# A change to a kernel

A Trainium2 kernel in Tile. Each change is traced through the code before it is run; then its result is given, and at the end why.

## The inputs

From the reference program:

~~~python
D_MODEL = 1024
BATCH = 1
SEQ = 256
DEPTH = 2
D_FF = 2816
D_POOL = 256
POOL_WINDOWS = (2, 4, 8, 16)
POOL_GROUP = D_POOL // len(POOL_WINDOWS)
D_CONV = 256
CONV_WIDTH = 3
NA_HEADS = 8
NA_HEAD_DIM = 64
D_NA = NA_HEADS * NA_HEAD_DIM
D_MIX = D_POOL + D_CONV + D_NA
GRID_W = 64
NA_ROWS = 8
NA_COLS = 16
D_IN = D_POOL + 3 * D_CONV + 3 * D_NA
ALPHA = (2.0 * DEPTH) ** 0.25
BETA = (8.0 * DEPTH) ** -0.25
LN_EPS = 1e-5
NEG_INF = -1e30
N_MEM = 256
N_BRANCH = 3
NORM_EPS = 1e-6
MLA_HEADS = 8
MLA_NOPE = 64
MLA_ROPE = 32
MLA_V = 64
MLA_Q_RANK = 256
MLA_KV_RANK = 128
ROPE_THETA = 10000.0
Q_BLOCK = 128
MLA_W = MLA_HEADS * MLA_V
GLA_HEADS = 4
GLA_DK = 64
GLA_DV = 128
GLA_GATE_RANK = 16
GLA_GATE_NORM = 16.0
GLA_CHUNK = 64
GLA_W = GLA_HEADS * GLA_DV
RWKV_HEADS = 8
RWKV_N = 64
RWKV_DECAY_RANK = 64
RWKV_ICLR_RANK = 64
RWKV_GATE_RANK = 160
RWKV_GN_EPS = 64e-5
RWKV_W = RWKV_HEADS * RWKV_N
RWKV_COLS = 3 * RWKV_W + RWKV_DECAY_RANK + RWKV_ICLR_RANK + RWKV_GATE_RANK
def setup_inputs(seed=0):
    out = dict(first_inputs(seed))
    for name, value in second_inputs(seed + 1).items():
        if name != "x":
            out[name + "_2"] = value
    return out
def setup_inputs(seed=0):
    import zlib
    import numpy as np
    out = dict(_drawn_inputs(seed))
    spreads = {}
    factors = {'rpb': 8.0,
     'mla_q_norm_2': 5.692,
     'mla_kv_norm_2': 3.02,
     'rwkv_ln_b_2': 14.844,
     'gla_norm_2': 3.162,
     'rwkv_w_decay_2': 4.166,
     'rwkv_a0_2': 3.785,
     'rwkv_k_k_2': 3.687,
     'rwkv_k_a_2': 3.153,
     'rwkv_ln_w_2': 3.571}
    for name, (base, spread) in spreads.items():
        noise = np.random.default_rng([zlib.crc32(name.encode()), seed]).standard_normal(out[name].shape)
        drawn = base * np.exp(spread * noise) if base else spread * noise
        out[name] = __import__('jax').numpy.asarray(drawn.astype(out[name].dtype))
    for name, factor in factors.items():
        out[name] = (out[name] * factor).astype(out[name].dtype)
    return out
~~~

## The kernel

This version passes the check below. Parts that the changes do not touch are left out, as marked.

~~~python
import itertools
import math
from contextlib import ExitStack
import concourse.bass as bass
import concourse.tile as tile
from concourse import mybir
from concourse.masks import make_identity
F32 = mybir.dt.float32
F32R = mybir.dt.float32r
U8 = mybir.dt.uint8
I32 = mybir.dt.int32
AF = mybir.ActivationFunctionType
ALU = mybir.AluOpType
AX = mybir.AxisListType
P = 128
S = 256
D = 1024
L = 2
FF = 2816
NFC = 11
ALPHA = (2.0 * L) ** 0.25
POOL_WINDOWS = (2, 4, 8, 16)
NA_SLOTS = (0, 2, 1, 3, 4, 6, 5, 7)
# ... lines 24 to 30 stand in the diff
GN_EPS = 64e-5
DECAY = math.exp(-0.5)
TWO_PI = 2.0 * math.pi
GLA_LEVELS = (64, 32, 16, 8, 4, 2, 1)
class Split:
    def __init__(self, pool, tag, nk):
        self.hi = []
        self.lo = []
        for k in range(0, nk, 4):
            n = min(4, nk - k)
            self.hi.append(pool.tile([P, n, S], F32R, tag=tag, name="sp_hi"))
            self.lo.append(pool.tile([P, n, S], F32R, tag=tag, name="sp_lo"))
    def h(self, k, c=slice(0, S)):
        return self.hi[k // 4][:, k % 4, c]
    def l(self, k, c=slice(0, S)):
        return self.lo[k // 4][:, k % 4, c]
def tok(t):
    return slice(t * P, (t + 1) * P)
class Gen:
    def __init__(self, ctx, tc, A, out):
        self.tc = tc
        self.nc = tc.nc
        self.A = A
        self.out = out
        self.phase = lambda n, bufs, side="left": tc.tile_pool(name=n, bufs=bufs, side=side, reuse_waits="tile")
        pool = lambda n, **k: ctx.enter_context(tc.tile_pool(name=n, **k))
        self.const = pool("const", bufs=1)
        self.raw = pool("raw", bufs=4)
        self.wgt = pool("wgt", bufs=5)
# ... lines 60 to 66 left out
        self.ident = self.const.tile([P, P], F32, tag="ident", name="ident")
# ... lines 68 to 78 left out
    def ring(self, key, banks):
        self.rings[key] = itertools.cycle(banks)
# ... lines 81 to 84 left out
    def bank(self, key="mm", name="acc"):
        i = next(self.rings[key])
        return self.psum.tile([P, 512], F32, tag=f"b{i}", name=name)
    def trbank(self, name="tr"):
        return self.bank("tr", name)
    def pg(self, shape, dt=F32, name="pg"):
        return self.page.tile(shape, dt, tag="pg", name=name)
    def small(self, n, name="s"):
        return self.sm.tile([P, n], F32, tag=f"s{n}", name=name, bufs=6)
    def load(self, src, lo=True):
        nc = self.nc
        n = src.shape[-1]
        w = self.raw.tile([P, n], F32, tag="raw", name="w_raw")
        nc.sync.dma_start(out=w, in_=src)
        wh = self.wgt.tile([P, n], F32R, tag="wh", name="w_hi")
        nc.scalar.activation(out=wh, in_=w, func=AF.Copy)
        if not lo:
            return wh, None
        wl = self.wgt.tile([P, n], F32R, tag="wl", name="w_lo")
        nc.vector.tensor_tensor(out=wl, in0=w, in1=wh, op=ALU.subtract)
        return wh, wl
    def mm3(self, out, ah, al, bh, bl, start, stop):
        mm = self.nc.tensor.matmul
        mm(out, lhsT=ah, rhs=bh, start=start, stop=False)
        mm(out, lhsT=ah, rhs=bl, start=False, stop=False)
        mm(out, lhsT=al, rhs=bh, start=False, stop=stop)
    def split_from(self, ps, hi, lo):
        self.nc.scalar.activation(out=hi, in_=ps, func=AF.Copy)
        self.nc.vector.tensor_tensor(out=lo, in0=ps, in1=hi, op=ALU.subtract)
# ... lines 114 to 141 left out
        acc = [[None, None], [None, None]]
# ... lines 143 to 194 left out
            def h(k, c):
                return hs[k // 2][:, 0, k % 2, c]
            @staticmethod
            def l(k, c):
                return hs[k // 2][:, 1, k % 2, c]
        self.rowsplit_gemm(H, lambda k: dn[k * P : (k + 1) * P, :], 2 * NFC, post)
    def ln_post(self, c, eps, g, b, xs, g2=None):
# ... lines 202 to 232 left out
    def block1(self, layers=L, stages=3 * L, chain=True):
        A = self.A
        nc = self.nc
        xs = Split(self.px, "px", 8)
# ... lines 237 to 285 left out
        acc = [self.bank(), self.bank()]
# ... lines 287 to 298 left out
    def mixer1(self, l, xs):
        A = self.A
# ... lines 301 to 309 left out
        kT = self.pg([P, 4, S], name="kT")
        def keep(dst):
            def f(m0, acc):
                nc.scalar.copy(out=dst[:, m0 : m0 + 2], in_=acc.rearrange("p (i s) -> p i s", i=2))
            return f
# ... lines 315 to 363 left out
                    pT = self.sm.tile([P, 4, P], F32, tag="hf", name="pT", bufs=HF)
# ... lines 365 to 374 left out
            o = self.sm.tile([P, 512], F32, tag="hf", name="o", bufs=HF)
# ... lines 376 to 385 left out
        acc = self.bank()
# ... lines 387 to 405 left out
        gbT = self.sm.tile([P, 2, S], F32, tag="hf", name="gbT", bufs=HF)
        nc.scalar.copy(out=gbT, in_=gb.rearrange("p (m s) -> p m s", m=2))
# ... lines 408 to 410 left out
        rc = self.sm.tile([P, 2, S], F32, tag="hf", name="rc", bufs=HF)
        nc.sync.dma_start(out=rc, in_=A["pool_rc"])
        bd = self.sm.tile([P, 2, P], F32, tag="hf", name="bd", bufs=HF)
        nc.sync.dma_start(out=bd, in_=A["pool_bd"][l])
        pT = self.sm.tile([P, 2, S], F32, tag="hf", name="poolT", bufs=HF)
# ... lines 416 to 452 left out
        yc = self.sm.tile([P, 2, S], F32, tag="hf", name="ycT", bufs=HF)
# ... lines 454 to 465 left out
    def setup2(self):
        nc = self.nc
        A = self.A
        c = self.const.tile([P, CF_N], F32, tag="cf", name="cf")
        nc.scalar.dma_start(out=c, in_=A["cf"])
        self.cf = lambda n: c[:, CF[n][0] : CF[n][0] + CF[n][1]]
        u = self.const.tile([P, CU_N], U8, tag="cu", name="cu")
        ur = self.raw.tile([P, CU_N], F32, tag="raw", name="cu_raw")
# ... lines 474 to 492 left out
        c2 = 507.0 / 2.0**18
# ... lines 494 to 502 left out
        self.cs = self.const.tile([P, S], F32, tag="cs", name="cs")
        v.tensor_scalar(out=self.cs, in0=a, scalar1=self.cf("sign"), scalar2=None, op0=ALU.mult)
        v.memset(self.cs[0:64, :], 1.0)
    def hf(self, shape, dt=F32, name="hf"):
        return self.sm.tile(shape, dt, tag="hf", name=name, bufs=HF)
    def sumsq(self, src, acc, scale=1.0):
        n = src.shape[-1]
        j = self.hf([P, n], name="sq")
        self.nc.scalar.activation(out=j, in_=src, func=AF.Square, scale=scale, accum_out=acc)
    def pow_half(self, v, n, mul, add, name="rstd"):
        nc = self.nc
        a = self.small(n, "ve")
        nc.vector.tensor_scalar(out=a, in0=v, scalar1=mul, scalar2=add, op0=ALU.mult, op1=ALU.add)
        r = self.small(n, name)
        nc.gpsimd.tensor_tensor(out=r, in0=a, in1=self.mhalf[:, :n], op=ALU.pow)
        return r
# ... lines 519 to 530 left out
    def rms_post(self, scale, res, g, g2, xs, spill=None):
# ... lines 532 to 557 left out
    def block2(self, layers=L, stages=4 * L, xs=None):
        A = self.A
        nc = self.nc
        tc = self.tc
        done = 0
# ... lines 563 to 571 left out
                    spill = [self.dr.tile([P, D], F32, tag=f"xs{t}", name="xs") for t in range(2)]
# ... lines 573 to 605 left out
    def ws(self, out, w, base, width, m, xs, nk):
        per = w[0][0].shape[-1] // width
        for k in range(nk):
            wh, wl = w[k // per]
            o = (k % per) * width + base
            self.mm3(out, wh[:, o : o + m], wl[:, o : o + m], xs.h(k), xs.l(k), k == 0, k == nk - 1)
    def shift(self, z, acc, mu, omu):
        nc = self.nc
        nc.scalar.activation(out=z, in_=acc, func=AF.Copy, scale=omu)
        nc.vector.scalar_tensor_tensor(
            out=z[:, 1:S], in0=acc[:, 0 : S - 1], scalar=mu, in1=z[:, 1:S], op0=ALU.mult, op1=ALU.add
        )
# ... lines 618 to 620 left out
        live = [[start, gen, prio, None] for gen, prio, start in threads]
# ... lines 622 to 644 left out
    def done(self, name):
        self.fresh.append(name)
    def mixer2(self, l, xs, ph):
# ... lines 648 to 655 stand in the diff
        rp = inner.enter_context(self.phase("rp", 1, "right"))
        self.mt = lambda shape, tag, bufs=1, dt=F32, name=None: mp.tile(shape, dt, tag=tag, name=name or tag, bufs=bufs)
        self.wk = lambda shape, name, dt=F32: mp.tile(shape, dt, tag="wk", name=name, bufs=WK)
# ... lines 659 to 664 stand in the diff
        self.run([
# ... lines 666 to 683 left out
    def rw_prep(self):
        A = self.A
        nc = self.nc
        V, SC, PE = nc.vector, nc.scalar, nc.tensor
        rt, l, xs, cf = self.rt, self.l, self.xs2, self.cf
        rv = self.rv = rt([P, 31], "rv")
        nc.scalar.dma_start(out=rv, in_=A["rv"][l])
        omu = rt([P, 15], "omu")
        V.tensor_scalar(out=omu, in0=rv[:, 0:15], scalar1=-1.0, scalar2=1.0, op0=ALU.mult, op1=ALU.add)
        ha = rt([P, 8], "ha")
        V.tensor_scalar(out=ha[:, 0:4], in0=rv[:, 15:19], scalar1=0.5, scalar2=None, op0=ALU.mult)
# ... lines 695 to 767 stand in the diff
            SC.activation(out=tha, in_=acc[:, S : 2 * S], func=AF.Tanh, scale=0.5, bias=ha[:, j : j + 1])
            lh = rt([P, 2, P], "tmp", 6, dt=F32R)
            ll = rt([P, 2, P], "tmp", 6, dt=F32R)
            SC.activation(out=lh, in_=c3(th), func=AF.Copy, bias=1.0)
            V.scalar_tensor_tensor(
                out=ll, in0=c3(th), scalar=1.0, in1=lh.bitcast(F32), op0=ALU.add, op1=ALU.subtract
            )
            yield 2.5
            acc = self.bank("rp")
            for c in range(2):
                PE.matmul(acc[:, c * S : (c + 1) * S], lhsT=lh[:, c], rhs=self.tri, start=True, stop=False)
                PE.matmul(acc[:, c * S : (c + 1) * S], lhsT=ll[:, c], rhs=self.tri, start=False, stop=True)
# ... lines 780 to 786 stand in the diff
            V.tensor_tensor(out=f[:, 1:2], in0=f[:, 0:1], in1=AR[:, 0, 1, P - 1 : P], op=ALU.mult)
# ... lines 788 to 798 stand in the diff
            BK = rt([P, 2, 2, P], "BK", 2)
            V.tensor_tensor(out=BK[:, :, 0], in0=c3(b1), in1=EI, op=ALU.mult)
# ... lines 801 to 831 left out
        def finish(j):
            yield f"rc{j}"
            Y, Vn, bon = self.Y.pop(j)
            rw = W.pop(j)
            G = self.bank("rp")
# ... lines 837 to 843 stand in the diff
                V.bn_stats(out=st[:, i], in_=Y[:, i * 64 : (i + 1) * 64])
            for i in range(4):
                V.bn_aggr(out=mv[:, i], in_=st[:, i])
            ve = rt([P, 4], "ve")
            V.tensor_scalar(out=ve, in0=mv[:, :, 1], scalar1=GN_EPS, scalar2=None, op0=ALU.add)
# ... lines 849 to 886 left out
    def rw_chain(self):
        nc = self.nc
        V, SC, PE = nc.vector, nc.scalar, nc.tensor
        rt, cf, cu = self.rt, self.cf, self.cu
        X = XT = None
        for j in range(4):
            yield f"rp{j}"
            AR, BK, Vn, Bn, bon, f = self.pairs.pop(j)
            MT = self.MT
            for c in range(2):
                for e in range(2):
# ... lines 898 to 905 left out
                    V.copy_predicated(
# ... lines 907 to 953 stand in the diff
            for c in range(2):
                rb, ub = acc[:, 3 * P * c : 3 * P * c + P], acc[:, P : 2 * P]
                if c:
                    PE.matmul(rb, lhsT=AR[:, 1, 0, :], rhs=Sb, start=True, stop=False)
                for e in range(2):
                    h = slice(e * 64, e * 64 + 64)
                    PE.matmul(rb[:, h], lhsT=MT[e][:, c, 2, :], rhs=Vn[:, c, h], start=c == 0, stop=c == 0 or e == 1)
                rh = rt([P, P], "rh")
# ... lines 962 to 968 stand in the diff
                if c:
                    PE.matmul(yc, lhsT=AR[:, 1, 1, :], rhs=Sb, start=True, stop=False)
                for e in range(2):
                    h = slice(c * P + e * 64, c * P + e * 64 + 64)
                    hv = slice(e * 64, e * 64 + 64)
# ... lines 974 to 990 left out
    def attn2(self):
        yield from self.mla()
        yield from self.gla()
    def mla(self):
        A = self.A
# ... lines 996 to 1032 stand in the diff
            kq = self.wk([P, 2, 2, S], "mla_kq")
            wh, wl = self.load(A["mla_kq"][l, g])
            nc.gpsimd.tensor_copy(kq[64:128, 0], self.krot[64:128, :].unsqueeze(1).to_broadcast([64, 2, S]))
# ... lines 1036 to 1055 left out
            for t in range(2):
# ... lines 1057 to 1075 left out
                rs = self.small(2, "rs2")
                V.reciprocal(rs, sm)
                res.append((s, rs))
                yield 2.0
            return res
        def values(g, res):
            ob = self.bank()
            o = self.hf([P, 2, P], name="mla_o")
            for t in range(2):
                s, rs = res[t]
                nt = t + 1
                tr = self.trbank()
                for h in range(2):
                    for k in range(nt):
                        PE.transpose(
                            tr[:, (h * nt + k) * P : (h * nt + k + 1) * P], s[:, h, k * P : (k + 1) * P], self.ident
                        )
                pT = self.hf([P, 2 * nt, P], name="mla_pT")
                SC.copy(out=pT, in_=tr[:, 0 : 2 * nt * P].rearrange("p (a q) -> p a q", a=2 * nt))
                for h in range(2):
                    for k in range(nt):
                        PE.matmul(
                            ob[:, t * P + h * 64 : t * P + h * 64 + 64], lhsT=pT[:, h * nt + k],
                            rhs=vn[:, k, (2 * g + h) * 64 : (2 * g + h) * 64 + 64], start=k == 0, stop=k == nt - 1,
                        )
                V.tensor_tensor(
                    out=o[:, t].rearrange("p (h d) -> p h d", h=2),
                    in0=ob[:, t * P : (t + 1) * P].rearrange("p (h d) -> p h d", h=2),
                    in1=rs.unsqueeze(2).to_broadcast([P, 2, 64]), op=ALU.mult,
                )
                yield 2.5
            tr = self.trbank()
            for t in range(2):
                PE.transpose(tr[:, t * P : (t + 1) * P], o[:, t], self.ident)
            self.split_from(tr[:, 0:S], oa.h(g), oa.l(g))
            yield 1.0
# ... lines 1112 to 1118 left out
        self.oa = oa
        self.done("oa")
        yield 0.5
    def gla(self):
        A = self.A
        nc = self.nc
# ... lines 1125 to 1147 stand in the diff
        V.scalar_tensor_tensor(out=e, in0=zs, scalar=-1.0, in1=zs, op0=ALU.mult, op1=ALU.min)
        SC.activation(out=e, in_=e, func=AF.Exp)
        SC.activation(out=e, in_=e, func=AF.Ln, bias=1.0)
        V.scalar_tensor_tensor(out=e, in0=zs, scalar=0.0, in1=e, op0=ALU.min, op1=ALU.subtract)
# ... lines 1152 to 1156 left out
        for dst, o, n in ((R, 0, 1024), (R1, 1024, 512)):
            raw = self.raw.tile([P, n], F32, tag="raw", name="gla_raw")
# ... lines 1159 to 1162 left out
        V.tensor_tensor(out=qk, in0=gqT, in1=kT, op=ALU.mult)
        acc = self.bank()
        for t in range(2):
            for j in range(2):
                PE.matmul(
                    acc[:, 4 * t + 2 * j : 4 * t + 2 * j + 2], lhsT=qk[:, j, tok(t)], rhs=cf("sel2"), start=True, stop=True
                )
        dk = self.small(8, "dk")
# ... lines 1171 to 1177 stand in the diff
            for half in range(2):
                rhs = R[:, 0:512] if half == 0 else (R[:, 512:1024] if t == 0 else R1)
                acc = self.bank()
                lc = slice(j * P, (j + 1) * P)
                PE.matmul(acc, lhsT=lah[:, t, lc], rhs=rhs, start=True, stop=False)
                PE.matmul(acc, lhsT=lal[:, t, lc], rhs=rhs, start=False, stop=True)
                SC.activation(
                    out=E[:, 4 * half : 4 * half + 4], in_=acc.rearrange("p (a t) -> p a t", a=4), func=AF.Exp,
                    scale=1.0 / 16.0,
# ... lines 1187 to 1227 left out
        for t in range(2):
# ... lines 1229 to 1258 left out
            if t == 0:
                yield "boa"
                ob = self.oT()
            self.transpose_split(o, ob, 0, t, 4)
            yield 6.0
        self.ob = ob
        self.done("ob")
        yield 0.5
    def fill2(self):
        A = self.A
# ... lines 1269 to 1316 stand in the diff
        acc = [self.bank("ff"), self.bank("ff")]
        for u, src in enumerate(units):
            wh, wl = self.load(src)
            for t in range(2):
                for kk in range(kpu):
                    k = u * kpu + kk
                    s = slice(kk * width, (kk + 1) * width)
                    self.mm3(
                        acc[t][:, :width], xs.h(k, tok(t)), xs.l(k, tok(t)), wh[:, s], wl[:, s], k == 0, k == 7
                    )
            yield DTF
        for t in range(2):
            consume(t, acc[t])
    def branch(self, i, n, os):
        nc = self.nc
        c = slice(n * 512, (n + 1) * 512)
        acc = [self.bank("ff"), self.bank("ff")]
        for u in range(2):
            wh, wl = self.load(self.A["w_branch"][self.l, i, n, u])
            for t in range(2):
                for kk in range(2):
                    k = 2 * u + kk
                    s = slice(kk * 512, (kk + 1) * 512)
                    self.mm3(acc[t], os.h(k, tok(t)), os.l(k, tok(t)), wh[:, s], wl[:, s], k == 0, k == 3)
            yield DTF
        for t in range(2):
            m = self.merged[t][:, c]
# ... lines 1344 to 1350 stand in the diff
        A = self.A
        nc = self.nc
        tc = self.tc
        V, SC, PE = nc.vector, nc.scalar, nc.tensor
# ... lines 1355 to 1367 left out
        kT = [mp.tile([P, 4, S], F32, tag="kT", name="kT", bufs=2) for _ in range(2)]
        qT = [mp.tile([P, 4, S], F32, tag="qT", name="qT", bufs=2) for _ in range(2)]
        vn = [mp.tile([P, D], F32, tag="vn", name="vn", bufs=2) for _ in range(2)]
        def keep(dst):
            def f(m0, acc):
                SC.copy(out=dst[:, m0 : m0 + 2], in_=acc.rearrange("p (i s) -> p i s", i=2))
            return f
# ... lines 1375 to 1378 left out
        pT = [mp.tile([P, 4, S], F32, tag="pT", name="pT", bufs=2) for _ in range(2)]
# ... lines 1380 to 1415 left out
        os = Split_of(op, "oT", 8, 4)
# ... lines 1417 to 1447 left out
def pack_chunks(w, width=512):
    import numpy as np
    *lead, k, n = w.shape
    kpu = 1024 // width
    a = w.reshape(*lead, k // (P * kpu), kpu, P, n // width, width)
    nl = len(lead)
    a = a.transpose(*range(nl), nl + 3, nl + 0, nl + 2, nl + 1, nl + 4)
    return np.ascontiguousarray(a).reshape(*lead, n // width, k // (P * kpu), P, kpu * width)
def layouts(inp):
# ... lines 1457 to 1475 left out
    cs = np.clip(c - 8, 0, 64 - 16)
# ... lines 1477 to 1504 left out
    o["ffn_out2"] = inp["w_ffn_out_2"]
    sizes = (256, 128, 32, 256, 256, 512, 512, 16, 512, 512, 512, 64, 64, 160, 3072)
    cq, ckv, kr, gq, gk, gv, gg, ga, zr, zk, zv, xw, xa, xg, gl = np.split(inp["w_in_2"], np.cumsum(sizes)[:-1], axis=2)
    zero16 = np.zeros((L, D, 16), f)
# ... lines 1509 to 1516 stand in the diff
    o["winF"] = pack_chunks(gg)[:, 0]
    o["winG"] = pack_chunks(gl)
    g = np.concatenate([inp["mla_q_norm_2"], inp["mla_kv_norm_2"]], axis=1)
    o["mla_g"] = g
    q = inp["mla_w_uq_2"].reshape(L, 256, 8, 96)
    q = np.concatenate([q, q[..., 80:96], q[..., 64:80]], axis=3).reshape(L, 256, 1024)
    q = pack_units(q, 256, 2)[:, :, 0]
    kv = inp["mla_w_ukv_2"].reshape(L, 128, 8, 128)
# ... lines 1525 to 1547 stand in the diff
    o["rw_ln"] = np.ascontiguousarray(ln.transpose(0, 2, 1, 3))
    wb = inp["w_branch_2"].reshape(L, 3, 512, D)
    o["w_branch"] = pack_chunks(wb)
    o["w_out2"] = inp["w_out_2"]
# ... lines 1552 to 1576 left out
    dup = np.zeros((P, 64))
# ... lines 1578 to 1585 left out
    lev = []
# ... lines 1587 to 1631 left out
        xs = g.block1()
        g.block2(xs=xs)
# ... lines 1634 to 1636 left out
~~~

## The check

Each version is built for the chip and then run in the instruction-level simulator with its race detector on. The run must end, and the outputs must be finite and agree with the reference within bounds. A version can fail by a data race, a semaphore race, a deadlock, NaN or inf, wrong values, a read of memory that it has not written, or a refusal by the build. The simulator fills memory that was never written with NaN and refuses most reads of bytes that still belong to an earlier tile. Tile gives a tile its slot at its first write; tiles of one tag take their slots in the order in which the code first writes them, while other ready work may be reordered; a deadlock over slots is found when the kernel is built.

## Change 1, to the kernel above

~~~diff
--- before.py
+++ after.py
@@ -24,7 +24,7 @@
 SKEW = 3
 HF = 6
 WK = 7
-DTF = 6.0
+DTF = 4.0
 T0F = 0.0
 PR = (300, 200, 100, 0)
 NORM_EPS = 1e-6
@@ -648,8 +648,8 @@
         nc = self.nc
         self.ring("ch", (4, 5))
         self.ring("rp", (2,))
-        self.ring("ff", (3, 6))
-        self.ring("mm", (0, 1, 7))
+        self.ring("ff", (3, 6, 7))
+        self.ring("mm", (0, 1))
         self.rings["tr"] = self.rings["mm"]
         inner = ExitStack()
         mp = ph.enter_context(self.phase("mp", 1, "right"))
@@ -659,6 +659,9 @@
         self.rt = lambda shape, tag, bufs=1, dt=F32: rp.tile(shape, dt, tag=tag, name=tag, bufs=bufs)
         self.l = l
         self.xs2 = xs
+        self.pairs = {}
+        self.Y = {}
+        self.z = {}
         self.merged = [self.mt([P, D], "merged", 2) for _ in range(2)]
         self.oc = Split_of(mp, "oc", 4, 2)
         self.oT = lambda: Split_of(mp, "oT", 4, 2)
@@ -695,73 +698,37 @@
         V.tensor_scalar(out=ha[:, 4:8], in0=rv[:, 23:27], scalar1=0.5, scalar2=None, op0=ALU.mult)
         cka = rt([P, 4], "cka")
         V.tensor_scalar(out=cka, in0=rv[:, 23:27], scalar1=-0.5, scalar2=1.0, op0=ALU.mult, op1=ALU.add)
-        wC = [self.load(A["winC"][l, u]) for u in range(4)]
-        acc = self.bank("rp")
-        self.ws(acc[:, 0:S], wC, 0, 512, P, xs, 8)
-        self.ws(acc[:, S : 2 * S], wC, 128, 512, P, xs, 8)
-        zwa = rt([P, S], "zwa")
-        self.shift(zwa, acc[:, 0:S], rv[:, 12:13], omu[:, 12:13])
-        sg0 = rt([P, S], "sg0")
-        self.shift(sg0, acc[:, S : 2 * S], rv[:, 13:14], omu[:, 13:14])
-        twx = rt([65, S], "twx")
-        V.memset(twx[64:65, :], 1.0)
-        SC.activation(out=twx[0:64, :], in_=zwa[0:64, :], func=AF.Tanh)
-        yield 8.0
-        acc = self.bank("ch")
-        misc = acc[:, 0:S]
-        self.ws(misc, wC, 256, 512, P, xs, 8)
-        self.ws(acc[:, S : 2 * S], wC, 384, 512, P, xs, 8)
-        af = self.af = self.mt([64, S], "af")
-        V.memset(af[0:32, :], 1.0)
-        SC.copy(out=af[0:16, :], in_=misc[0:16, :])
-        kz = self.hf([P, S], name="kz")
-        V.tensor_tensor(out=kz[64:128, :], in0=misc[64:128, :], in1=self.cs[64:128, :], op=ALU.mult)
-        sg1 = af
-        self.shift(sg1[32:64, :], misc[32:64, :], rv[32:64, 14:15], omu[32:64, 14:15])
-        self.gqT = self.mt([P, 2, S], "gqT")
-        SC.activation(out=self.gqT[:, 0], in_=acc[:, S : 2 * S], func=AF.Copy, scale=0.125)
-        kb = self.bank("ch")
-        PE.matmul(kb[64:128, 0:S], lhsT=cf("dup")[64:128, :], rhs=kz[64:128, :], start=True, stop=True)
-        self.krot = self.mt([P, S], "krot")
-        SC.copy(out=self.krot[64:128, :], in_=kb[64:128, 0:S])
+        self.omu = omu
+        self.done("rv")
+        yield 0.1
+        yield "vec"
+        zwa, sg0, sg1 = self.zwa, self.sg0, self.af
+        SC.activation(out=zwa[64:128, :], in_=zwa[64:128, :], func=AF.Tanh)
         for s in (sg0, sg1[32:64, :]):
             SC.activation(out=s, in_=s, func=AF.Tanh, scale=0.5)
             V.tensor_scalar(out=s, in0=s, scalar1=1.0, scalar2=None, op0=ALU.add)
-        self.done("misc")
-        yield 8.0
         MT = self.MT = [rt([P, 2, 4, P], f"MT{e}") for e in range(2)]
         for e in range(2):
             nc.gpsimd.memset(MT[e], 0.0)
-        self.pairs = {}
-        self.Y = {}
         tmp = lambda name: rt([P, S], "tmp", 6)
         c3 = lambda a: a.rearrange("p (c t) -> p c t", c=2)
         KS = -0.5 * DECAY
         W = {}
         def prep(j):
-            w = [self.load(A["winD"][l, j, u]) for u in range(4)]
             rw = W[j] = rt([P, 3, P], "rw", 2)
             nc.scalar.dma_start(out=rw, in_=A["rw_w"][l, j])
-            z = []
-            acc = self.bank("rp")
-            for i in range(2):
-                a = acc[:, i * S : (i + 1) * S]
-                self.ws(a, w, i * P, 384, P, xs, 8)
-                zt = rt([P, S], "z", 3)
-                self.shift(zt, a, rv[:, 4 * i + j : 4 * i + j + 1], omu[:, 4 * i + j : 4 * i + j + 1])
-                z.append(zt)
-                yield 3.0
-            zr, zk = z
+            yield f"z{j}"
+            zr, zk, zv = self.z.pop(j)
             kk = tmp("kk")
             V.tensor_scalar(out=kk, in0=zk, scalar1=rv[:, 19 + j : 20 + j], scalar2=None, op0=ALU.mult)
             sq = tmp("sq")
             V.tensor_tensor(out=sq, in0=kk, in1=kk, op=ALU.mult)
             acc = self.bank("rp")
             for t in range(2):
-                PE.matmul(
-                    acc[:, t * P : (t + 1) * P], lhsT=twx[0:65, tok(t)], rhs=rw[0:65, 0, :], start=True, stop=True
-                )
-            PE.matmul(acc[:, S : 2 * S], lhsT=rw[64:128, 1, :], rhs=zwa[64:128, :], start=True, stop=True)
+                o = acc[:, t * P : (t + 1) * P]
+                PE.matmul(o, lhsT=zwa[64:128, tok(t)], rhs=rw[64:128, 0, :], start=True, stop=False)
+                PE.matmul(o, lhsT=self.af[0:1, tok(t)], rhs=rw[0:1, 0, :], start=False, stop=True)
+            PE.matmul(acc[:, S : 2 * S], lhsT=rw[0:64, 1, :], rhs=zwa[0:64, :], start=True, stop=True)
             th = tmp("th")
             SC.activation(out=th, in_=acc[:, 0:S], func=AF.Tanh, scale=0.5)
             tha = tmp("tha")
@@ -780,7 +747,7 @@
             a4 = acc.rearrange("p (c k t) -> p c k t", c=2, k=2)
             AR = rt([P, 2, 2, P], "AR", 2)
             SC.activation(out=AR, in_=a4, func=AF.Exp, scale=KS)
-            EI = rt([P, 2, P], "EI")
+            EI = tmp("EI").rearrange("p (c t) -> p c t", c=2)
             SC.activation(out=EI, in_=a4[:, :, 1, :], func=AF.Exp, scale=-KS)
             f = rt([P, 2], "f", 2)
             V.reciprocal(f[:, 0:1], AR[:, 1, 0, 0:1])
@@ -788,11 +755,8 @@
             yield 2.5
             acc = self.bank("rp")
             PE.matmul(acc[:, 0:S], lhsT=cf("blk2"), rhs=sq, start=True, stop=True)
-            self.ws(acc[:, S : 2 * S], w, 2 * P, 384, P, xs, 8)
             V.tensor_scalar(out=sq, in0=acc[:, 0:S], scalar1=2e-24, scalar2=None, op0=ALU.max)
             V.reciprocal(sq, sq)
-            zv = rt([P, S], "z", 3)
-            self.shift(zv, acc[:, S : 2 * S], rv[:, 8 + j : 9 + j], omu[:, 8 + j : 9 + j])
             b1 = tmp("b1")
             V.scalar_tensor_tensor(out=b1, in0=tha, scalar=1.0, in1=kk, op0=ALU.add, op1=ALU.mult)
             V.tensor_tensor(out=b1, in0=b1, in1=sq, op=ALU.mult)
@@ -837,7 +801,7 @@
             for t in range(2):
                 g = G[:, t * P : (t + 1) * P]
                 PE.matmul(g, lhsT=sg0[:, tok(t)], rhs=rw[:, 2, :], start=True, stop=False)
-                PE.matmul(g, lhsT=sg1[32:64, tok(t)], rhs=rw[32:64, 1, :], start=False, stop=True)
+                PE.matmul(g, lhsT=sg1[32:64, tok(t)], rhs=rw[32:64, 0, :], start=False, stop=True)
             st = rt([P, 4, 6], "st")
             mv = rt([P, 4, 2], "mv")
             for i in range(4):
@@ -907,47 +871,41 @@
                         MT[e][:, c], cu("rw").rearrange("p (k t) -> p k t", k=4), b.rearrange("p (k t) -> p k t", k=4)
                     )
                 yield 2.0
-            X = [rt([P, 2, P], f"X{e}") for e in range(2)]
-            XT = [rt([P, 2, P], f"XT{e}") for e in range(2)]
-            b = [self.bank("ch"), self.bank("ch")]
-            bc = lambda a, n: a.unsqueeze(1).to_broadcast([P, 2, n])
-            c2 = lambda a: a.rearrange("p (c t) -> p c t", c=2)
+            X = rt([P, 4, P], "X")
+            XT = rt([P, 4, P], "XT")
+            bw = self.bank("ch")
+            bt = self.bank("ch")
+            m4 = lambda a: a.rearrange("p (m t) -> p m t", m=4)
+            bc = lambda a, n: a.unsqueeze(1).to_broadcast([P, 4, n])
             for e in range(2):
-                V.tensor_tensor(out=XT[e], in0=MT[e][:, :, 0, :], in1=bc(cf("low1"), P), op=ALU.mult)
-                V.tensor_tensor(out=XT[e], in0=bc(self.ident, P), in1=XT[e], op=ALU.subtract)
-                for c in range(2):
-                    PE.transpose(b[e][:, S + c * P : S + (c + 1) * P], XT[e][:, c], self.ident)
-                SC.copy(out=X[e], in_=c2(b[e][:, S : 2 * S]))
-            yield 1.5
+                xe = XT[:, 2 * e : 2 * e + 2]
+                V.tensor_tensor(out=xe, in0=MT[e][:, :, 0, :], in1=bc(cf("low1"), P)[:, 0:2], op=ALU.mult)
+            V.tensor_tensor(out=XT, in0=bc(self.ident, P), in1=XT, op=ALU.subtract)
+            for m in range(4):
+                PE.transpose(bt[:, m * P : (m + 1) * P], XT[:, m], self.ident)
+            SC.copy(out=X, in_=m4(bt))
+            yield 2.5
             for i, s in enumerate((2, 4, 8, 16, 32, 64)):
                 right = lambda a: a.rearrange("p (n two s) -> p n two s", two=2, s=s)[:, :, 1, :]
-                Ym = []
-                for e in range(2):
-                    for c in range(2):
-                        PE.matmul(
-                            b[e][:, c * 64 : c * 64 + 64], lhsT=MT[e][:, c, 0, :], rhs=right(X[e][:, c]),
-                            start=True, stop=True,
-                        )
-                    y = rt([P, 2, 64], f"Ym{e}")
-                    V.tensor_tensor(
-                        out=y, in0=c2(b[e][:, 0:P]), in1=bc(cf("lev")[:, 64 * i : 64 * i + 64], 64), op=ALU.mult
-                    )
-                    Ym.append(y)
-                    if i:
-                        for c in range(2):
-                            PE.transpose(b[e][:, S + c * P : S + (c + 1) * P], X[e][:, c], self.ident)
-                        SC.copy(out=XT[e], in_=c2(b[e][:, S : 2 * S]))
-                for e in range(2):
-                    for c in range(2):
-                        PE.matmul(
-                            b[e][:, P + c * 64 : P + c * 64 + 64], lhsT=XT[e][:, c, :], rhs=Ym[e][:, c, :],
-                            start=True, stop=True,
-                        )
-                    xr = right(X[e].rearrange("p c t -> p (c t)"))
-                    V.tensor_tensor(
-                        out=xr, in0=xr, in1=b[e][:, P : 2 * P].rearrange("p (n s) -> p n s", s=s), op=ALU.subtract
-                    )
-                yield 2.5
+                for m in range(4):
+                    PE.matmul(
+                        bw[:, m * 64 : m * 64 + 64], lhsT=MT[m // 2][:, m % 2, 0, :], rhs=right(X[:, m]),
+                        start=True, stop=True,
+                    )
+                if i:
+                    for m in range(4):
+                        PE.transpose(bt[:, m * P : (m + 1) * P], X[:, m], self.ident)
+                Ym = rt([P, 4, 64], "Ym")
+                V.tensor_tensor(out=Ym, in0=m4(bw[:, 0:S]), in1=bc(cf("lev")[:, 64 * i : 64 * i + 64], 64), op=ALU.mult)
+                if i:
+                    SC.copy(out=XT, in_=m4(bt))
+                for m in range(4):
+                    PE.matmul(bw[:, S + m * 64 : S + m * 64 + 64], lhsT=XT[:, m], rhs=Ym[:, m], start=True, stop=True)
+                xr = right(X.rearrange("p m t -> p (m t)"))
+                V.tensor_tensor(
+                    out=xr, in0=xr, in1=bw[:, S : 2 * S].rearrange("p (n s) -> p n s", s=s), op=ALU.subtract
+                )
+                yield 3.0
             Y = self.bank("ch", "Y")
             acc = self.bank("ch")
             Sb = None
@@ -962,7 +920,7 @@
                 SC.copy(out=rh, in_=rb)
                 for e in range(2):
                     h = slice(e * 64, e * 64 + 64)
-                    PE.matmul(ub[:, h], lhsT=X[e][:, c, :], rhs=rh[:, h], start=True, stop=True)
+                    PE.matmul(ub[:, h], lhsT=X[:, 2 * e + c], rhs=rh[:, h], start=True, stop=True)
                 nu = rt([P, P], "nu")
                 SC.activation(out=nu, in_=ub, func=AF.Copy, scale=-1.0)
                 yc = Y[:, c * P : (c + 1) * P]
@@ -996,37 +954,14 @@
         nc = self.nc
         V, SC, PE = nc.vector, nc.scalar, nc.tensor
         cf, l, xs = self.cf, self.l, self.xs2
-        cn = [self.wk([P, 3, S], "cn", F32R) for _ in range(2)]
-        gq = self.hf([P, 384], name="gq")
-        nc.scalar.dma_start(out=gq, in_=A["mla_g"][l : l + 1, :].partition_broadcast(P))
-        wB = [self.load(A["winB"][l, u]) for u in range(4)]
-        for t in range(2):
-            acc = self.bank()
-            for k in range(8):
-                wh, wl = wB[k // 2]
-                s = slice((k % 2) * 384, (k % 2) * 384 + 384)
-                self.mm3(acc[:, :384], xs.h(k, tok(t)), xs.l(k, tok(t)), wh[:, s], wl[:, s], k == 0, k == 7)
-            ss = self.small(2, "ss2")
-            self.sumsq(acc[:, 0:256], ss[:, 0:1], 1.0 / 16.0)
-            self.sumsq(acc[:, 256:384], ss[:, 1:2], 128.0**-0.5)
-            r = self.pow_half(ss, 2, 1.0, NORM_EPS)
-            cq = self.hf([P, 384], name="cq")
-            for i, s in enumerate((slice(0, 256), slice(256, 384))):
-                V.scalar_tensor_tensor(
-                    out=cq[:, s], in0=acc[:, s], scalar=r[:, i : i + 1], in1=gq[:, s], op0=ALU.mult, op1=ALU.mult
-                )
-            tr = self.trbank()
-            for i in range(3):
-                PE.transpose(tr[:, i * P : (i + 1) * P], cq[:, i * P : (i + 1) * P], self.ident)
-            self.split_from(tr[:, 0:384].rearrange("p (n f) -> p n f", n=3), cn[0][:, :, tok(t)], cn[1][:, :, tok(t)])
-            yield 8.0
+        yield "cn"
+        cn = self.cn
         wv, wvl = self.load(A["mla_v"][l])
         vn = self.wk([P, 2, 512], "mla_v")
         for t in range(2):
             acc = self.bank()
             self.mm3(acc, cn[0][:, 2, tok(t)], cn[1][:, 2, tok(t)], wv, wvl, True, True)
             SC.copy(out=vn[:, t], in_=acc)
-        yield "misc"
         oa = self.oT()
         sc = 96.0**-0.5
         def scores(g):
@@ -1125,23 +1060,13 @@
         V, SC, PE = nc.vector, nc.scalar, nc.tensor
         cf, cu, l, xs = self.cf, self.cu, self.l, self.xs2
         gqT, af = self.gqT, self.af
-        w = [self.load(A["winE"][l, u]) for u in range(4)]
-        acc = self.bank()
-        for m in range(2):
-            self.ws(acc[:, m * S : (m + 1) * S], w, m * P, 384, P, xs, 8)
-        SC.activation(out=gqT[:, 1], in_=acc[:, 0:S], func=AF.Copy, scale=0.125)
-        kT = self.mt([P, 2, S], "gkT")
-        SC.copy(out=kT[:, 0], in_=acc[:, S : 2 * S])
-        yield 6.0
-        acc = self.bank()
-        self.ws(acc[:, 0:S], w, 2 * P, 384, P, xs, 8)
-        SC.copy(out=kT[:, 1], in_=acc[:, 0:S])
-        yield 4.0
-        wal = self.hf([17, 256], name="wal")
+        yield "gk"
+        kT = self.gkT
+        wal = self.hf([32, 256], name="wal")
         nc.scalar.dma_start(out=wal, in_=A["wal"][l])
         acc = self.bank()
         for t in range(2):
-            PE.matmul(acc[:, t * 256 : (t + 1) * 256], lhsT=af[0:17, tok(t)], rhs=wal, start=True, stop=True)
+            PE.matmul(acc[:, t * 256 : (t + 1) * 256], lhsT=af[0:32, tok(t)], rhs=wal, start=True, stop=True)
         zs = self.hf([P, 512], name="zs")
         SC.copy(out=zs, in_=acc)
         e = self.hf([P, 512], name="eabs")
@@ -1171,7 +1096,7 @@
         SC.copy(out=dk, in_=acc[:, 0:8])
         yield "glav"
         vn, Gt = self.gv, self.gG
-        k128 = self.mt([P, 2, P], "k128")
+        k128 = self.mt([P, 2, P], "krot", name="k128")
         U = {}
         def decays(t, j):
             E = self.wk([P, 8, P], "gla_E")
@@ -1269,48 +1194,137 @@
         nc = self.nc
         V, SC = nc.vector, nc.scalar
         l, xs = self.l, self.xs2
-        gn = self.mt([P, P], "gn")
-        nc.scalar.dma_start(out=gn, in_=A["gla_n"][l : l + 1, :].partition_broadcast(P))
+        yield "rv"
+        rv, omu, rt, cf = self.rv, self.omu, self.rt, self.cf
+        def low_rank():
+            wC = [self.load(A["winC"][l, u]) for u in range(4)]
+            acc = self.bank("ff")
+            self.ws(acc[:, 0:S], wC, 0, 512, P, xs, 8)
+            self.ws(acc[:, S : 2 * S], wC, 128, 512, P, xs, 8)
+            self.zwa = rt([P, S], "zwa")
+            self.shift(self.zwa, acc[:, 0:S], rv[:, 12:13], omu[:, 12:13])
+            self.sg0 = rt([P, S], "sg0")
+            self.shift(self.sg0, acc[:, S : 2 * S], rv[:, 13:14], omu[:, 13:14])
+            yield 2 * DTF
+            acc = self.bank("ff")
+            misc = acc[:, 0:S]
+            self.ws(misc, wC, 256, 512, P, xs, 8)
+            self.ws(acc[:, S : 2 * S], wC, 384, 512, P, xs, 8)
+            af = self.af = self.mt([64, S], "af")
+            SC.copy(out=af[0:32, :], in_=misc[0:32, :])
+            V.memset(af[0:1, :], 1.0)
+            self.shift(af[32:64, :], misc[32:64, :], rv[32:64, 14:15], omu[32:64, 14:15])
+            self.done("vec")
+            kz = self.hf([P, S], name="kz")
+            V.tensor_tensor(out=kz[64:128, :], in0=misc[64:128, :], in1=self.cs[64:128, :], op=ALU.mult)
+            self.gqT = self.mt([P, 2, S], "gqT")
+            SC.activation(out=self.gqT[:, 0], in_=acc[:, S : 2 * S], func=AF.Copy, scale=0.125)
+            yield 2 * DTF
+            kb = self.bank("mm")
+            nc.tensor.matmul(kb[64:128, 0:S], lhsT=cf("dup")[64:128, :], rhs=kz[64:128, :], start=True, stop=True)
+            self.krot = self.mt([P, S], "krot")
+            SC.copy(out=self.krot[64:128, :], in_=kb[64:128, 0:S])
+        def recur(j):
+            w = [self.load(A["winD"][l, j, u]) for u in range(4)]
+            z = self.z[j] = []
+            for i in range(3):
+                if i != 1:
+                    acc = self.bank("ff")
+                a = acc[:, (i % 2) * S : (i % 2 + 1) * S]
+                self.ws(a, w, i * P, 384, P, xs, 8)
+                zt = rt([P, S], "z", 6)
+                self.shift(zt, a, rv[:, 4 * i + j : 4 * i + j + 1], omu[:, 4 * i + j : 4 * i + j + 1])
+                z.append(zt)
+                if i == 2:
+                    self.done(f"z{j}")
+                yield DTF
+        def latent():
+            cn = self.cn = [self.wk([P, 3, S], "cn", F32R) for _ in range(2)]
+            gq = self.hf([P, 384], name="gq")
+            nc.scalar.dma_start(out=gq, in_=A["mla_g"][l : l + 1, :].partition_broadcast(P))
+            def keep(t, acc):
+                ss = self.small(2, "ss2")
+                self.sumsq(acc[:, 0:256], ss[:, 0:1], 1.0 / 16.0)
+                self.sumsq(acc[:, 256:384], ss[:, 1:2], 128.0**-0.5)
+                r = self.pow_half(ss, 2, 1.0, NORM_EPS)
+                cq = self.hf([P, 384], name="cq")
+                for i, s in enumerate((slice(0, 256), slice(256, 384))):
+                    V.scalar_tensor_tensor(
+                        out=cq[:, s], in0=acc[:, s], scalar=r[:, i : i + 1], in1=gq[:, s], op0=ALU.mult, op1=ALU.mult
+                    )
+                tr = self.trbank()
+                for i in range(3):
+                    nc.tensor.transpose(tr[:, i * P : (i + 1) * P], cq[:, i * P : (i + 1) * P], self.ident)
+                self.split_from(
+                    tr[:, 0:384].rearrange("p (n f) -> p n f", n=3), cn[0][:, :, tok(t)], cn[1][:, :, tok(t)]
+                )
+                if t:
+                    self.done("cn")
+            yield from self.nat_steps(xs, [A["winB"][l, u] for u in range(4)], 384, keep)
+        def gla_qk():
+            w = [self.load(A["winE"][l, u]) for u in range(4)]
+            kT = self.gkT = self.mt([P, 2, S], "gkT")
+            acc = self.bank("ff")
+            for m in range(2):
+                self.ws(acc[:, m * S : (m + 1) * S], w, m * P, 384, P, xs, 8)
+            SC.activation(out=self.gqT[:, 1], in_=acc[:, 0:S], func=AF.Copy, scale=0.125)
+            SC.copy(out=kT[:, 0], in_=acc[:, S : 2 * S])
+            yield 2 * DTF
+            acc = self.bank("ff")
+            self.ws(acc[:, 0:S], w, 2 * P, 384, P, xs, 8)
+            SC.copy(out=kT[:, 1], in_=acc[:, 0:S])
+            self.done("gk")
+            yield DTF
         def gate(i, dst):
             for n in range(2):
                 yield from self.nat_steps(
                     xs, [A["winG"][l, 2 * i + n, u] for u in range(4)], 512,
-                    lambda t, a: SC.activation(out=dst[t][:, n * 512 : (n + 1) * 512], in_=a, func=AF.Tanh, scale=0.5),
-                )
-        yield from gate(0, self.merged)
-        vn = self.wk([P, 2, 512], "gla_v")
-        yield from self.nat_steps(
-            xs, [A["winA"][l, u] for u in range(4)], 512, lambda t, a: SC.copy(out=vn[:, t], in_=a)
-        )
-        Gt = self.wk([P, 2, 512], "gla_g")
-        def keep_g(t, a):
-            th = self.mt([P, 512], "gth", 4)
-            SC.activation(out=th, in_=a, func=AF.Tanh, scale=0.5)
-            V.scalar_tensor_tensor(out=th, in0=th, scalar=1.0, in1=a, op0=ALU.add, op1=ALU.mult)
-            V.tensor_tensor(
-                out=Gt[:, t].rearrange("p (h v) -> p h v", h=4), in0=th.rearrange("p (h v) -> p h v", h=4),
-                in1=gn.unsqueeze(1).to_broadcast([P, 4, P]), op=ALU.mult,
+                    lambda t, a: SC.activation(out=dst(t, n), in_=a, func=AF.Tanh, scale=0.5),
+                )
+        def gla_v():
+            vn = self.gv = self.wk([P, 2, 512], "gla_v")
+            yield from self.nat_steps(
+                xs, [A["winA"][l, u] for u in range(4)], 512, lambda t, a: SC.copy(out=vn[:, t], in_=a)
             )
-        yield from self.nat_steps(xs, [A["winF"][l, u] for u in range(4)], 512, keep_g)
-        self.gv, self.gG = vn, Gt
-        self.done("glav")
-        for i in (1, 2):
-            self.gth = []
+        def gla_g():
+            Gt = self.gG = self.wk([P, 2, 512], "gla_g")
+            gn = self.hf([P, P], name="gn")
+            nc.scalar.dma_start(out=gn, in_=A["gla_n"][l : l + 1, :].partition_broadcast(P))
+            def keep(t, a):
+                th = self.mt([P, 512], "gth", 4)
+                SC.activation(out=th, in_=a, func=AF.Tanh, scale=0.5)
+                V.scalar_tensor_tensor(out=th, in0=th, scalar=1.0, in1=a, op0=ALU.add, op1=ALU.mult)
+                V.tensor_tensor(
+                    out=Gt[:, t].rearrange("p (h v) -> p h v", h=4), in0=th.rearrange("p (h v) -> p h v", h=4),
+                    in1=gn.unsqueeze(1).to_broadcast([P, 4, P]), op=ALU.mult,
+                )
+            yield from self.nat_steps(xs, [A["winF"][l, u] for u in range(4)], 512, keep)
+            self.done("glav")
+        def gates(i):
+            self.gth = {(t, n): self.mt([P, 512], "gth", 4) for n in range(2) for t in range(2)}
+            yield from gate(i, lambda t, n: self.gth[t, n])
+        def product(i, os):
             for n in range(2):
-                th = [self.mt([P, 512], "gth", 4) for _ in range(2)]
-                self.gth.append(th)
-                yield from self.nat_steps(
-                    xs, [A["winG"][l, 2 * i + n, u] for u in range(4)], 512,
-                    lambda t, a: SC.activation(out=th[t], in_=a, func=AF.Tanh, scale=0.5),
-                )
-            if i == 1:
-                yield "oa"
-                for n in range(2):
-                    yield from self.branch(0, n, self.oa)
-                self.done("boa")
-                yield "ob"
-                for n in range(2):
-                    yield from self.branch(1, n, self.ob)
+                yield from self.branch(i, n, os())
+        yield from low_rank()
+        yield from recur(0)
+        yield from latent()
+        yield from recur(1)
+        yield from gla_v()
+        yield from gla_qk()
+        yield from gla_g()
+        yield "rp0"
+        yield from recur(2)
+        yield from gate(0, lambda t, n: self.merged[t][:, n * 512 : (n + 1) * 512])
+        yield "rp1"
+        yield from recur(3)
+        yield from gates(1)
+        yield "oa"
+        yield from product(0, lambda: self.oa)
+        self.done("boa")
+        yield "ob"
+        yield from product(1, lambda: self.ob)
+        yield from gates(2)
         yield "oc"
     def nat_steps(self, xs, units, width, consume):
         kpu = 8 // len(units)
@@ -1344,7 +1358,7 @@
             if i == 0:
                 nc.vector.scalar_tensor_tensor(out=m, in0=m, scalar=1.0, in1=acc[t], op0=ALU.add, op1=ALU.mult)
             else:
-                th = self.gth[n][t]
+                th = self.gth[t, n]
                 nc.vector.scalar_tensor_tensor(out=th, in0=th, scalar=1.0, in1=acc[t], op0=ALU.add, op1=ALU.mult)
                 nc.vector.tensor_tensor(out=m, in0=m, in1=th, op=ALU.add)
     def mem_attn(self, l, xs, ph):
@@ -1509,8 +1523,8 @@
     krs = np.concatenate([kr[..., 16:], kr[..., :16]], axis=2)
     o["winA"] = pack_chunks(gv)[:, 0]
     o["winB"] = pack_units(np.concatenate([cq, ckv], axis=2), 384, 2)[:, 0]
-    misc = [ga, zero16, xg[..., 128:], kr, krs]
-    o["winC"] = pack_chunks(np.concatenate([xw, xa, xg[..., :128], *misc, gq[..., :128]], axis=2))[:, 0]
+    misc = [zero16, ga, xg[..., 128:], kr, krs]
+    o["winC"] = pack_chunks(np.concatenate([xa, xw, xg[..., :128], *misc, gq[..., :128]], axis=2))[:, 0]
     d = np.stack([a.reshape(L, D, 4, P) for a in (zr, zk, zv)], axis=3).reshape(L, D, 4 * 384)
     o["winD"] = pack_units(d, 384, 2)
     o["winE"] = pack_units(np.concatenate([gq[..., 128:], gk], axis=2), 384, 2)[:, 0]
@@ -1525,23 +1539,27 @@
     o["mla_v"] = np.ascontiguousarray(kv[..., 64:].reshape(L, 128, 512))
     kn = kv[..., :64].reshape(L, 128, 4, 128).transpose(0, 2, 1, 3)
     o["mla_kq"] = np.concatenate([kn, q], axis=3)
-    o["wal"] = np.concatenate([inp["gla_w_alpha_2"], inp["gla_b_alpha_2"][:, None]], axis=1)
+    wal = np.zeros((L, 32, 256), f)
+    wal[:, 0] = inp["gla_b_alpha_2"]
+    wal[:, 16:] = inp["gla_w_alpha_2"]
+    o["wal"] = wal
     o["gla_n"] = inp["gla_norm_2"]
     mu = inp["rwkv_mu_2"]
     rv = np.zeros((L, P, 31), f)
     col = lambda a: a.reshape(L, -1, P).transpose(0, 2, 1)
     rv[:, :, 0:12] = col(mu[:, :1536])
-    rv[:, :, 12] = mu[:, 1536:1664]
+    rv[:, :64, 12] = mu[:, 1600:1664]
+    rv[:, 64:, 12] = mu[:, 1536:1600]
     rv[:, :, 13] = mu[:, 1664:1792]
     rv[:, 32:64, 14] = mu[:, 1792:1824]
     for i, n in enumerate(("a0", "k_k", "k_a", "r_k")):
         rv[:, :, 15 + 4 * i : 19 + 4 * i] = col(inp[f"rwkv_{n}_2"])
     o["rv"] = rv
     wr = np.zeros((L, 3, P, 512), f)
-    wr[:, 0, :64] = inp["rwkv_w_decay_2"]
-    wr[:, 0, 64] = inp["rwkv_w0_2"]
-    wr[:, 1, 32:64] = inp["rwkv_w_gate_2"][:, 128:]
-    wr[:, 1, 64:128] = inp["rwkv_w_iclr_2"]
+    wr[:, 0, 64:] = inp["rwkv_w_decay_2"]
+    wr[:, 0, 0] = inp["rwkv_w0_2"]
+    wr[:, 0, 32:64] = inp["rwkv_w_gate_2"][:, 128:]
+    wr[:, 1, :64] = inp["rwkv_w_iclr_2"]
     wr[:, 2] = inp["rwkv_w_gate_2"][:, :128]
     o["rw_w"] = np.ascontiguousarray(wr.reshape(L, 3, P, 4, P).transpose(0, 3, 2, 1, 4))
     ln = np.stack([inp["rwkv_ln_w_2"], inp["rwkv_ln_b_2"]], axis=1).reshape(L, 2, 4, P)
~~~

### Trace

1. The hunks, in order.
- Constants and rings: `DTF` 6 to 4, bank 7 moves from `mm` to `ff`, and `pairs`, `Y`, `z` are created in `mixer2`.
- `rw_prep`: projections leave for `fill2`. Waits `vec` and `z{j}` arrive. `twx` goes. The decay product is split in two, operands swap halves, and `EI` joins tag `tmp` (6 slots).
- `finish`: the gate weight moves to `rw[32:64, 0, :]`.
- `rw_chain`: `X`, `XT`, `Ym` hold four matrices, with banks `bw` and `bt`.
- `mla`/`gla`: waits `cn` and `gk`. `wal` has 32 rows and `k128` takes tag `krot`.
- `fill2`: all projections, `z` with 6 slots, `gth` keyed by `(t, n)`.
- `layouts`: columns of `winC`, rows of `wal`, `rv` column 12 and `rw_w`.

2. Do the rings still cover their tiles? `low_rank` takes `ff` banks 3 and 6, and `recur(0)` takes 7 and 3. Only `fill2` draws from `ff`, and each accumulator's readers stand before its bank returns. `kb` and the transposes use 0 and 1. Two banks suffice for `ob` and a `tr`: in `values` at t=0, `ob` gets 0 and `tr` gets 1. At t=1 `tr` gets 0 while `ob` is live in code order. But `ob` is first written after that `tr` at t=0, and its t=1 reads come later.

3. The previous step needs correction against the passing ring of three. There `ob` got 0 and the `tr` tiles 1, 7 and 0. In `values` the draws now are: `ob` tag b0, `tr` (t=0) b1, `tr` (t=1) b0, last `tr` b1. `ob`'s last read is the t=1 `V.tensor_tensor`, which needs `pT`, which needs `tr` at t=1. That `tr` is first written after `ob`'s first write and wants the one slot of b0, if the tag has one. Lines 60 to 66, where `psum` and its bufs are made, are left out. With one buffer this would be a cycle: `tr` waits for `ob`'s release, and `ob`'s last reader waits for `tr`. In the old ring, `ob`=0, `tr`=1, `tr`=7, last `tr`=0, and the last one came after `ob`'s last read.

4. Is `tr` really drawn from the same iterator? `self.rings["tr"] = self.rings["mm"]` says so, and `bank` does `i = next(self.rings[key])` with tag `f"b{i}"`. The ring is `itertools.cycle((0, 1))`. Eight banks exist and rings name 0 to 7, each tile being `[P, 512]` F32, which is 2 KiB or one whole bank. Eight tags of one bank fill PSUM exactly, so each tag can have only one slot. Other threads use `ch`, `rp` and `ff`; `fill2` also draws `mm` in `low_rank` and `latent`, but both finish before `cn` is done and `mla` passes its wait.

5. Run `values(0, res)` by hand. Draw `ob` = b0 (say). t=0: `tr` = b1, two transposes (nt=1), `pT` copied, two matmuls write `ob[:, 0:128]`, so b0 goes to `ob`. `V.tensor_tensor` reads `ob`, then `yield 2.5`. t=1: `tr` = b0; `PE.transpose(tr[...])` is the new tile's first write. It must wait until every accessor of `ob` is done. Among the remaining accessors are the matmuls at t=1 into `ob[:, 128:256]`, whose `lhsT=pT` is `SC.copy` out of that same `tr`. The cycle is closed: `tr` waits on `ob`, `ob`'s matmuls wait on `pT`, and `pT` waits on `tr`. Starting the ring at 1 gives the same with the banks swapped. Could a draw by a different thread fall in between and shift the parity? The `yield 2.5` allows it, but `rw_prep` draws `rp`, `rw_chain` draws `ch`, and `fill2` after `cn` draws `ff` only in `recur`, `nat_steps`, `branch` and `gla_qk`. `gla` is sequential after `mla`. No such draw exists in the printed lines.

6. What of the split decay product? `zwa[64:128]` by `rw[64:128, 0]` starts the group `o`, and `self.af[0:1]` by `rw[0:1, 0]` ends it. The first occupies array rows 64 to 127, the second the strip at row 0, both writing one bank and quadrants. The Trainium skill's PSUM page warns that different row tiles must not write one bank at once, and that software must order them. The old `twx[0:65]` product spanned both halves. The third product, `rw[0:64, 1, :]`, adds another tile at row 0. Nothing printed separates them but queue order, so this is a possible conflict, met only when the instructions run.

7. Are the layouts consistent? `winC` gives xa rows 0 to 63 and xw rows 64 to 127. `rv[:64, 12]` takes mu 1600:1664 and `rv[64:]` takes 1536:1600. In the misc block, zero16+ga+32+32+32 = 128. Row 0 of `af` is set to 1.0 after the copy; rows 1 to 15 are zeros against zero rows of `wal`. The values match.

8. Chain indices: m = 2e+c, `MT[m // 2][:, m % 2]` and `X[:, 2 * e + c]` agree. For s=2, `right` on 512 columns gives n=128 of 2, 256 columns; for s=64, n=4. `bw[:, S:2*S]` has 256. All fit.

9. `z` slots: z0 and z1 fill 6; `recur(2)` sits behind `rp0` and `recur(3)` behind `rp1`, so z0 and z1 have been read in code order. `krot`: its readers are in `mla`, and `k128` is taken after in `gla`. `EI` in `tmp`: kk, sq, tha and EI are live with th, lh and ll dead, but lines 801 to 831 are left out. `gth[t, n]` agrees between `gates` and `branch`.

10. Weighing. The bank cycle in `values` depends only on the ring `(0, 1)` and code order, and the build meets it before anything runs. The row-tile conflict is real only at run time, so it ranks second. The uncertainty is in the hidden psum allocation, but eight whole-bank tags leave one slot each. A deadlock found when the kernel is built is expected.

Verdict before the run: it deadlocks (chance of passing: 12 in 100).

### Result

The version deadlocked.

~~~text
DeadlockException: Deadlock detected!
Tile tr_10717 (needed by I-10718, InstMatmult from kernel.py::1025) is waiting for a slot of tag 'b1' of pool 'ps' (bufs=1); all of that tag's slots are held by acc_10667.
Tile acc_10782 (needed by I-10783, InstMatmult from kernel.py::108) is waiting for a slot of tag 'b0' of pool 'ps' (bufs=1); all of that tag's slots are held by tr_10761.
Tile rw_11902 (needed by I-11903, InstDMACopy from kernel.py::719) is waiting for a slot of tag 'rw' (without tag= or offset=, a tile's tag is its name) of pool 'rp' (bufs=2); all of that tag's slots are held by rw_10219, rw_11130.
Tile w_hi_11360 (needed by I-11361, InstActivation from kernel.py::100) is waiting for a slot of tag 'wh' of pool 'wgt' (bufs=5); all of that tag's slots are held by w_hi_10769, w_hi_11045, w_hi_11342, w_hi_11348, w_hi_11354.
Tile w_raw_11675 (needed by I-11676, InstDMACopy from kernel.py::98) is waiting for a slot of tag 'raw' of pool 'raw' (bufs=4); all of that tag's slots are held by gla_raw_11410, w_raw_11358, w_raw_11567, w_raw_11627.
If the tiles on a line above must be live at the same time, raise bufs= for their tag or give some of them another tag.
  line 1647, in kernel: with tile.TileContext(nc) as tc, ExitStack() as ctx:
~~~

## Trying a fix

Steps 3 and 5 found this. Line 1025 is the `PE.transpose` in `values`: `tr_10717` wants `b1`, whose one slot `acc_10667`, there `ob`, holds. That is step 5 with the banks swapped. The repair must supply a third `mm` bank; the ring line is the fault, and left-out `mm` users likely need it too.

~~~diff
--- before.py
+++ after.py
@@ -649,6 +649,6 @@
         self.ring("ch", (4, 5))
         self.ring("rp", (2,))
-        self.ring("ff", (3, 6, 7))
-        self.ring("mm", (0, 1))
+        self.ring("ff", (3, 6))
+        self.ring("mm", (0, 1, 7))
         self.rings["tr"] = self.rings["mm"]
         inner = ExitStack()
~~~

With three banks, `ob`, the two `tr` tiles of the loop and the last `tr` take x, y, z and x, and the last follows `ob`'s final read. `fill2` draws from `ff` one step after another and never needs more than two at once. The other lines of the message are likely consequences. The remaining risk is a hidden second fault: SBUF space with six `z` slots, `EI` in `tmp`, or a race in the new schedule. Chance of passing: 70 in 100.

The patched version failed with a data race.

~~~text
PsumBankConflict: PSUM bank conflict (core 0): PE WRITE(acc_10075) and the earlier PE WRITE(acc_10075) both use PSUM bank 6, partitions 0-31, and nothing orders them: the earlier instruction is PE instruction #5660 and engine PE is only synchronized with PE instructions through #5657. PSUM collision: two Tensor Engine matmuls from different row tiles (stationary operands at SBUF partitions 64 and 0, tiling mode 64x128) write the same PSUM bank quadrant (partitions 0-127 and 0-127) without ordering. The PE array runs different row tiles of one tiling mode concurrently; on trn2 this is NRT error 1004 (PSUM_COLLISION) at 4 or more fp32 columns per matmul and silently wrong sums at 1-2 columns. Order the two with a semaphore wait, or put them on different banks. (neuron-cc's scheduler fences such pairs, in a pass concourse does not run; Tile serializes the accesses to each PSUM bank.)
[cut]
~~~

### A second try, on top of the first

The run shows the first fault gone: the build passed its slots, and the conflict that it hid now shows, which step 10 ranked second. `acc_10075` is likely the `acc` of `prep`. For each `t` it takes `lhsT=zwa[64:128, ...]` and then the one-row `self.af[0:1, ...]`, five products with the closing `rw[0:64, 1, :]`. If PE is ordered through #5657 and these are #5658 to #5662, #5660 is the `zwa[64:128]` product at t=1 and #5662 the `rw[0:64, 1, :]` one: stationary partitions 64 and 0, both in 64-row tiles, one bank. The old product, 65 rows, spanned both halves. The swap of operand halves set it off. The repair must supply a wait between these two; a fresh `rp` tile after the read into `th` gives it without another bank.

~~~diff
--- before.py
+++ after.py
@@ -729,7 +729,8 @@
                 PE.matmul(o, lhsT=zwa[64:128, tok(t)], rhs=rw[64:128, 0, :], start=True, stop=False)
                 PE.matmul(o, lhsT=self.af[0:1, tok(t)], rhs=rw[0:1, 0, :], start=False, stop=True)
-            PE.matmul(acc[:, S : 2 * S], lhsT=rw[0:64, 1, :], rhs=zwa[0:64, :], start=True, stop=True)
             th = tmp("th")
             SC.activation(out=th, in_=acc[:, 0:S], func=AF.Tanh, scale=0.5)
+            acc = self.bank("rp")
+            PE.matmul(acc[:, S : 2 * S], lhsT=rw[0:64, 1, :], rhs=zwa[0:64, :], start=True, stop=True)
             tha = tmp("tha")
             SC.activation(out=tha, in_=acc[:, S : 2 * S], func=AF.Tanh, scale=0.5, bias=ha[:, j : j + 1])
~~~

The new tile takes the one `rp` slot only after the read into `th`, which itself waits for the decay products, so the row-0 product is ordered after the row-64 ones. No yield lies between, and `th` needs nothing from the new tile, so no slot cycle arises. The one-row bias product still follows a row-64 product without a wait; by the count it is of another tiling mode and was not reported. A fault hidden behind the stop remains possible. Chance of passing: 72 in 100.

The patched version passed the check.

Both faults are gone for the check; the patched version was not run on a chip. The pass, with only that product moved to a later tile, bears out that `acc_10075` was the `acc` of `prep`. The patch cures the row-tile fault with one wait. The first try, partly guessing at left-out `mm` users, gives up the ring change. "must supply a third `mm` bank" is false: drawing `ob` inside the `t` loop breaks the printed cycle too. "The repair must supply a wait between these two" is false: the message names different banks as the other cure. "The swap of operand halves set it off" is false: cutting the 65-row product to 64 rows did.

## Why change 1 failed

The rule for the first fault, one slot held until every accessor is done, comes from the builder's slot behaviour. With `(0, 1, 7)` the first three draws were distinct banks, and `ob`'s bank returned only for the last `tr`, whose transposes read the finished `o`.

The second fault has another rule. The Trainium skill's PSUM page says that two TensorE writes from different row tiles of one tiling mode into one bank and quadrant collide. Where both write one tile with nothing between them, as here, Tile leaves such a pair to queue order, which does not keep row tiles apart. Before the change `twx[0:65]` needed the full-height mode, so it and the `zwa[64:128, :]` product were not two tiles of one mode. Cut to 64 rows, the decay product shares the mode of the other half's product, whichever half each takes.

On a chip. The build stops while the instructions are being ordered, so no program exists and nothing reaches a chip.

The trace in hindsight. The forecast of a deadlock was right. Step 5 decided it, with step 4's count of eight one-bank tags; the hidden buffer count inferred there is confirmed by `bufs=1`. Step 2's "Two banks suffice" is false: at t=1 `tr` needs the bank of an unfinished `ob`, as step 3 corrects. The blocked tag is 'b1', the swapped case that step 5 allowed for.

Step 6's row-tile doubt was real and showed once the build passed. By the reported mode, the pair is the two 64-row products; the one-row `self.af[0:1]` product, which the step puts first, is not reported. The patched version keeps that product behind a row-64 one and passes. Step 9 rests on left-out lines for `tmp` and `krot`; the passing run met no fault there.

To carry over. When a ring of one-slot PSUM banks is shortened, write out the draws of each routine and check that no bank returns while its earlier tile still awaits an instruction that depends on the new tile. When the row count or the start partition of a matmul changes, check which row tile and tiling mode each product on its bank now takes, and what orders them.
